# A change to a kernel

A Trainium2 kernel in raw Bass. Each change is traced through the code before it is run; then its result is given, and at the end why.

## The inputs

From the reference program:

~~~python
D_MODEL = 1024
BATCH = 1
SEQ = 256
DEPTH = 2
GRID_W = 64
CTX_LEN = 256
D_SSM = 512
SSM_GROUP = 16
N_SSM_GROUPS = D_SSM // SSM_GROUP
SSM_STATE = 64
D_CONV = 512
CONV_WIDTH = 31
CONV_PAD = CONV_WIDTH // 2
D_MIX = D_SSM + D_CONV
D_IN = D_SSM + 2 * D_CONV
D_FF = 2816
N_EXPERTS = 8
TOP_K = 2
D_FF_EXPERT = 2816
N_MOD = 6
EPS = 1e-6
DT_MIN = 1e-3
DT_MAX = 1e-1
kernel_name = "hybrid_s5_conformer_moe_dit"
~~~

The reference program's inputs, by name, type and shape:

~~~text
x: float32 [1, 256, 1024]
c: float32 [1, 1024]
ctx: float32 [1, 256, 1024]
c_ctx: float32 [1024]
w_ada: float32 [2, 1024, 6144]
b_ada: float32 [2, 6144]
g_pre_mix: float32 [2, 1024]
g_post_mix: float32 [2, 1024]
g_pre_ffn: float32 [2, 1024]
g_post_ffn: float32 [2, 1024]
w_in: float32 [2, 1024, 1536]
ssm_lam_re: float32 [2, 2, 32, 64]
ssm_lam_im: float32 [2, 2, 32, 64]
ssm_log_dt: float32 [2, 2, 32]
ssm_b_re: float32 [2, 2, 32, 64, 16]
ssm_b_im: float32 [2, 2, 32, 64, 16]
ssm_c_re: float32 [2, 2, 32, 16, 64]
ssm_c_im: float32 [2, 2, 32, 16, 64]
ssm_d: float32 [2, 512]
ssm_w_glu: float32 [2, 512, 512]
ssm_b_glu: float32 [2, 512]
conv_w: float32 [2, 31, 512]
conv_b: float32 [2, 512]
conv_ln_g: float32 [2, 512]
conv_ln_b: float32 [2, 512]
w_out: float32 [2, 1024, 1024]
ffn_w_gate: float32 [1, 1024, 2816]
ffn_w_up: float32 [1, 1024, 2816]
ffn_w_down: float32 [1, 2816, 1024]
moe_w_router: float32 [1, 1024, 8]
moe_b_router: float32 [1, 8]
moe_w_gate: float32 [1, 8, 1024, 2816]
moe_w_up: float32 [1, 8, 1024, 2816]
moe_w_down: float32 [1, 8, 2816, 1024]
~~~

## The kernel

This version passes the check below. Parts that the changes do not touch are left out, as marked.

~~~python
from contextlib import ExitStack
import concourse.bass as bass
from concourse import mybir
ALU = mybir.AluOpType
ACT = mybir.ActivationFunctionType
AX_X = mybir.AxisListType.X
F32 = mybir.dt.float32
I32 = mybir.dt.int32
U32 = mybir.dt.uint32
P = 128
HP = 64
TWO_PI = 6.283185307179586
# ... lines 13 to 18 left out
def hybrid_backbone(nc, x, c, ctx_in, c_ctx, w_ada, b_ada, g_pre_mix, g_post_mix, g_pre_ffn, g_post_ffn, w_in,
# ... lines 20 to 22 left out
    _, S, D = x.shape
    T = 2 * S
    L = w_ada.shape[0]
    KC = D // P
# ... lines 27 to 42 left out
    LAT = slice(S, T)
    ALL = slice(0, T)
    assert (S, D, L, DS, G, NS, GH, FN) == (256, 1024, 2, 512, 32, 64, 16, 22) and FE == FF
    with ExitStack() as stack:
        sems = {}
        def sem(name):
            if name not in sems:
                sems[name] = stack.enter_context(nc.semaphore(name))
            return sems[name]
        def sb(name, shape, dt=F32):
            return stack.enter_context(nc.sbuf_tensor(name, shape, dt))
        hT = sb("hT", [P, KC, T])
        aT = sb("aT", [P, KC, T])
# ... lines 56 to 60 left out
        ps = stack.enter_context(nc.psum_tensor("ps", [P, 8, 512], F32))
# ... lines 62 to 80 left out
        yE = view(0, [KC, T], "k t")
# ... lines 82 to 115 left out
        ones = sb("ones", [P, P])
        before = sb("before", [P, P])
        eyeh = sb("eyeh", [P, GH])
        eps_t = sb("eps_t", [P, 1])
# ... lines 120 to 138 left out
        sq = sb("sq", [P, 2, T])
        std = sb("std", [P, T])
        rstd = sb("rstd", [P, T])
# ... lines 142 to 144 left out
        gpre = std[:, 256:512].rearrange("p (d r q b) -> p d r q b", d=2, r=2, q=HQ)
        tS = sg[:, 0, :].rearrange("p (i d r x) -> p i d r x", i=2, d=2, r=2)
        dg = sb("dg", [P, 4, P])
        wr = sb("wr", [P, KC, NE])
        br = sb("br", [1, NE])
        lg = sb("lg", [P, 2, NE])
        top = sb("top", [P, 2, 8])
        topi = sb("topi", [P, 2, 8], U32)
        topf = sb("topf", [P, 2, 8])
        hot = sb("hot", [P, 2, 2, NE])
        gw = sb("gw", [P, 2, 4])
        gate = sb("gate", [P, 2, NE])
        mask = sb("mask", [P, 2, NE])
        key = sb("key", [P, NE])
        above = dg[:, 0, 0:NE * NE].rearrange("p (a e) -> p a e", a=NE)
        rank = sb("rank", [P, NE])
        cap = sb("cap", [P, NE])
        slot0 = sb("slot0", [P, NE])
        rel = sb("rel", [P, 2, NE])
        late = sb("late", [P, 2, NE])
        slot_of = sb("slot_of", [P, 2, NE])
        hotslot = dg[:, 1, 0:4 * NE].rearrange("p (i j e) -> p i j e", i=2, j=2)
        mine = sb("mine", [P, 2, 2])
        who = sb("who", [P, NE])
        who_i = sb("who_i", [P, NE], I32)
        most = sb("most", [P, 1])
        most_i = sb("most_i", [P, 1], I32)
        ssq = sb("ssq", [P, 2])
# ... lines 173 to 178 stand in the diff
        def table(h, qq, d):
            if qq == 0:
                return Fq[:, d]
            if h:
                v = work[:, 13824:14848] if d == 0 else aT[:, 2:4, :].rearrange("p k t -> p (k t)")
                return v.rearrange("p (r q x) -> p r q x", r=2, q=4)
            return F1[:, d]
        def quarter(l, h, qq):
            return 4 * l + 2 * h + (1 - qq if h else qq)
        ORDER = [0, PAD]
        for k in range(2, CW, 2):
            ORDER += [k] + ([k - 1 if k <= PAD else k + 1] if k < CW - 1 else [])
        assert sorted(ORDER) == list(range(CW))
        def exchanged(l, m):
            return aT[:, MC + m, LAT if l else ALL].rearrange("p (i t) -> p i t", t=S)
        xin = aT[:, :, :].rearrange("p k t -> p (k t)").rearrange("p (i n) -> p i n", i=4)
        def slot(n):
            return ring[:, (n % 3) * SLOT:(n % 3 + 1) * SLOT]
        def cols(w, a, b, at=0):
            return at, w.shape[0] // P, b - a, w[:, a:b].rearrange("(k p) n -> p k n", p=P)
        FU = FN // 2
        FH = KC // 2
        Sums = view(0, [2, 4, FH, P], "j s k m")
        Tsum = view(15872, [3, FH, 2, P], "n k i t")
        by_half = lambda v: v.rearrange("p (i h t) -> p i h t", i=2, h=2)
        B_of = aT[:].rearrange("p k (i h t) -> p k i h t", i=2, h=2)
        def T_of(n):
            return B_of[:, 0:FH, :, 1, :] if n == 3 else Tsum[:, {1: 0, 2: 1, 4: 2}[n]]
# ... lines 207 to 209 left out
        def carried(b, n):
            return sq[:, b % 2, 256 * n:256 * n + 256].rearrange("p (i t) -> p i t", i=2)
# ... lines 212 to 227 left out
        for l in range(L):
# ... lines 229 to 237 left out
            steps += [[cols(w_glu[l], 0, DS)]]
            used += [(f"glu_done{l}", MC)]
            at["out", l] = len(steps)
            steps += [[cols(w_out[l], 512 * i, 512 * i + 512)] for i in range(2)]
            used += [(f"y_done{4 * l + 1}", 4 * i + 4) for i in range(2)]
            if l == 0:
                add_unit(*UNITS[3])
                for i in range(FU):
                    at["ffn", i] = len(steps)
                    steps.append([cols(w, FF // 2 * h + P * i, FF // 2 * h + P * i + P, 2048 * j + 1024 * h)
                                  for j, w in enumerate((ffn_gate[0], ffn_up[0])) for h in range(2)])
                    used.append(("ffn_p", 14 * i + 14))
                at["down"] = len(steps)
                steps += [[cols(ffn_down[0], P * i, P * i + P)] for i in range(KC)]
                used += [("y_done3", i + 1) for i in range(KC)]
                add_unit(*UNITS[4])
        grouped = {at["glu", l]: w_glu[l] for l in range(L)}
        grouped.update({at["out", l] + i: w_out[l][:, 512 * i:512 * i + 512] for l in range(L) for i in range(2)})
        landed = []
        per_slot = [0, 0, 0]
        for n, s in enumerate(steps):
            per_slot[n % 3] += 16 * (len(s) if n not in grouped else MC + (grouped[n].shape[0] > DS))
            landed.append(per_slot[n % 3])
        def by_group(w, axis):
            if axis == 0:
                return w.rearrange("(h q a c) n -> h a q c n", h=2, a=2, c=GH)
            return w.rearrange("p (h q a c) -> p h a q c", h=2, a=2, c=GH)
        def weights(n, i=0):
            a, k, w, _ = steps[n][i]
# ... lines 267 to 272 stand in the diff
            return [(1, LAT)] if cs == LAT else [(0, slice(0, S)), (1, LAT)]
        flat_pad = apad[:].rearrange("p m i t -> p (m i t)")[:, 0:2 * D]
        ftok = flat_pad.rearrange("p (i n) -> p i n", i=2)
        CHUNK = [(0, 1024), (1024, 1024), (2048, 768)]
        NC = len(CHUNK)
        items = [(r, c) for p in range(NH) for c in range(NC) for r in (p, NH + p)]
        NI = len(items)
        def big(i):
            return items[i][0] < NH
        def heavy(i):
            return items[i][0] < NW
        def width(i):
            return CHUNK[items[i][1]][1]
        def parts(i):
            return 2 if big(i) else 1
        def piece(i, j):
            w = width(i)
            if heavy(i):
                return min(4, w // P - 4 * j), 512 * j, P, 4 * j
            if j:
                return 2, w // 2, TP * (w // 256), 4
            return w // 256, 0, P, 0
        def hidden(i):
            w = width(i)
            if heavy(i):
                return [(slice(0, P), 0, 0, w)]
            if not big(i):
                return [(slice(0, P), 0, 0, w // 2)]
            if w == 1024:
# ... lines 302 to 318 left out
        def wblock(n):
            n %= NBUF
            b = ring[:, 2048 * n:2048 * n + 2048] if n < 8 else \
                aT[:].rearrange("p k t -> p (k t)")[:, 2048 * (n - 8):2048 * (n - 8) + 2048]
# ... lines 323 to 432 left out
        def _(pool):
# ... lines 434 to 440 left out
            pool.memset(ones[:], 1.0).then_inc(n, 1)
            pool.memset(eps_t[:], EPS).then_inc(n, 1)
# ... lines 443 to 453 left out
            pool.affine_select(out=before[:], in_=ones[:], compare_op=ALU.is_gt, fill=0.0, base=0,
# ... lines 455 to 467 left out
        def _(act):
# ... lines 469 to 515 left out
                for k in range(k0, k1):
                    i = (l * MC + m) * CW + k
                    if i >= 8:
                        act.wait_ge(sem("tap_used"), i - 7)
                    act.activation(dgs[:, i % 8, :], eye2, ACT.Copy, scale=cwT[:, m, l * CW + ORDER[k]:l * CW + ORDER[k] + 1])\
                        .then_inc(sem("tap"), 1)
            def exchange(l, m):
                act.wait_ge(sem(f"gated{l}"), MC)
                for a in range(2):
                    to, fr = slice(HP * (1 - a), HP * (1 - a) + HP), slice(HP * a, HP * a + HP)
                    act.activation(exchanged(l, m)[to], apad[fr, m, l:2, PAD:PAD + S], ACT.Copy).then_inc(sem("exchanged"), 1)
            def sort_glu(l, k):
                n = at["glu", l]
                act.wait_ge(sem(f"ring_in{n % 3}"), landed[n])
                dst = sorted_glu(l)[:, k, :].rearrange("p (h a q c) -> p h a q c", h=2, a=2, c=GH)
                for h in range(2):
                    last = act.activation(dst[:, h], by_group(weights(n)[:, k, :], 1)[:, h], ACT.Copy)
                last.then_inc(sem("glu_sorted"), 1)
            def last_taps(l):
                for k in range(MC):
                    taps(l, 3, CW - MC + k, CW - MC + k + 1)
                    sort_glu(l, k)
            def vg_sig(l, m):
                act.wait_ge(sem(f"vg_done{l}"), m + 1)
                g = ps[:, 4 + m, S:T] if l else ps[:, 5 + 2 * (m % 2), :]
                act.activation(apad[:, m, l:2, PAD:PAD + S], g.rearrange("p (i t) -> p i t", t=S), ACT.Sigmoid)\
                    .then_inc(sem("vg_sig"), 1)
            def norm(n, src, ready):
# ... lines 544 to 549 stand in the diff
                    act.activation(sq[:, i % 2, cs], src(k), ACT.Square, scale=D ** -0.5).then_inc(sem("sq_ready"), 1)
                root(n)
            def root(n):
                cs = norm_cols(n)
                act.wait_ge(sem("sq_used"), KC * n + KC)
                act.activation(std[:, cs], ps[:, 6, cs], ACT.Sqrt, bias=eps_t[:, 0:1]).then_inc(sem("std_ready"), 1)
            def shift(n):
                l, i = n // 4, 3 * (n % 4 // 2)
                for k in range(KC):
                    for j, (s, cols_) in enumerate(streams(norm_cols(n))):
                        act.wait_ge(sem(f"scaled{n}"), k * len(streams(norm_cols(n))) + j + 1)
                        act.activation(aT[:, k, cols_], aT[:, k, cols_], ACT.Identity,
                                       bias=modT[:, l, KC * i + k, s:s + 1]).then_inc(sem(f"a_ready{n}"), 1)
            def conv_out(l, m):
                act.wait_ge(sem("tap_used"), (l * MC + m + 1) * CW)
                n = T - S * l
                act.activation(aT[:, MC + m, S * l:T], ps[:, 7, 0:n], ACT.Identity,
                               bias=vT[:, 72 + MC * l + m:73 + MC * l + m])
                act.activation(apad[:, m, l:2, PAD:PAD + S], ps[:, 6, 0:n].rearrange("p (i t) -> p i t", t=S), ACT.Copy)\
                    .then_inc(sem(f"conv_copied{l}"), 1)
            root(0)
            for l in range(L):
                lat = LAT if l else ALL
                n0 = 4 * l
                if l:
                    norm(n0, lambda k: hT[:, k, norm_cols(n0)], lambda k: act.wait_ge(sem("h_ready3"), k + 1))
                shift(n0)
                def copy_t1(i):
                    act.wait_ge(sem(f"u_done{l}"), i + 1)
                    act.activation(T1[:, :, i, :], ps[:, i, :].rearrange("p (g h) -> p g h", h=GH), ACT.Copy).then_inc(sem("t1_copied"), 1)
                def copy_x(h):
                    for i in range(4):
                        act.wait_ge(sem("x_done"), 4 * (2 * l + h) + i + 1)
# ... lines 583 to 598 left out
                def gelu(h):
                    act.wait_ge(sem("z_turned"), 2 * l + h + 1)
                    for a in range(2):
                        act.activation(aT[:, 2 * h + a, :].rearrange("p (b i t) -> p i b t", i=NB, t=CL),
# ... lines 603 to 650 left out
                taps(l, 1, 8, 24)
                copy_r(1, 1, R_BANKS)
                taps(l, 1, 24, CW)
                taps(l, 2, 0, 8)
                conv_out(l, 1)
                taps(l, 2, 8, CW)
                taps(l, 3, 0, 8)
                conv_out(l, 2)
                taps(l, 3, 8, CW - MC)
                last_taps(l)
                conv_out(l, 3)
                copy_yt(1)
                gelu(1)
                for m in range(MC):
                    act.wait_ge(sem("centred"), MC * l + m + 1)
                    if m >= 2:
                        act.wait_ge(sem("ln_used"), MC * l + m - 1)
                    act.activation(sq[:, m % 2, lat], aT[:, MC + m, lat], ACT.Square, scale=DS ** -0.5).then_inc(sem("ln_sq"), 1)
                act.wait_ge(sem("ln_used"), MC * l + MC)
                act.activation(std[:, lat], ps[:, 6, lat], ACT.Sqrt, bias=eps_t[:, 0:1]).then_inc(sem("ln_std"), 1)
                for m in range(MC):
                    act.wait_ge(sem(f"glu_done{l}"), m + 1)
                    if m >= 2:
                        act.wait_ge(sem("glu_used"), MC * l + m - 1)
                    act.activation(sg[:, m % 2, lat], ps[:, m, lat], ACT.Sigmoid,
                                   bias=vT[:, 64 + MC * l + m:65 + MC * l + m]).then_inc(sem("glu_sig"), 1)
                for m in range(MC):
                    act.wait_ge(sem("ln_scaled"), MC * l + m + 1)
# ... lines 679 to 685 stand in the diff
                    for b in range(2 * FU):
                        if b >= 2:
                            act.wait_ge(sem("ffn_c"), 7 * b - 7)
                        for i, n in enumerate((1, 5)):
                            act.wait_ge(sem("ffn_p"), made(b, n))
                            act.activation(carried(b, i), product(n), ACT.Copy).then_inc(sem("ffn_t"), 1)
                        if b % 2 == 0:
# ... lines 693 to 699 stand in the diff
                    .then_inc(sem("ftok_copied"), 1)
            act.wait_ge(sem("top2"), 1)
            act.activation(gw[:, :, 1:2], gw[:, :, 0:1], ACT.Exp).then_inc(sem("gate_exp"), 1)
            for i in range(4):
                act.wait_ge(sem("htok_turned"), i + 1)
                act.activation(htok[:, i // 2, 512 * (i % 2):512 * (i % 2) + 512], ps[:, i, :], ACT.Copy)\
                    .then_inc(sem("htok_copied"), 1)
            act.wait_ge(sem("gain_rows"), 1)
            act.activation(arow.rearrange("p (b n) -> p b n", b=2), ps[:, 6:8, :], ACT.Copy).then_inc(sem("arow_copied"), 1)
            def experts(ph):
                b0, t0, i0, p0 = ph * n_blocks, ph * n_parts, ph * NI, ph * NH
                for k in range(KC):
                    act.wait_ge(sem("gathered"), KC * ph + k + 1)
                    b = 2 * (k % 4)
                    act.activation(xg[:, k, :], ps[:, b:b + 2, :].rearrange("p b n -> p (b n)")[:, 0:NSLOTS], ACT.Copy)\
                        .then_inc(sem("moved"), 1)
                for i in range(4):
                    act.wait_ge(sem("gates_turned"), 5 * ph + i + 1)
                    act.activation(Gt[:, 4 * (i // 2):4 * (i // 2) + 4, P * (i % 2):P * (i % 2) + P],
                                   ps[:, i, :].rearrange("p (r s) -> p r s", r=4), ACT.Copy).then_inc(sem("moved"), 1)
                act.wait_ge(sem("gates_turned"), 5 * ph + 5)
                act.activation(Gt[:, NE:NE + NW, :].rearrange("p r (t s) -> p t r s", t=2),
                               ps[:, 4, :].rearrange("p (t r s) -> p t r s", t=2, r=NW), ACT.Copy).then_inc(sem("moved"), 1)
                def copy_turned(i):
                    for j in range(parts(i)):
                        act.wait_ge(sem("h_turned"), t0 + turned[i] - parts(i) + j + 1)
                        if i >= 2:
                            act.wait_ge(sem("block_used"), b0 + down_end[i - 2])
# ... lines 728 to 760 left out
            act.activation(who[:, 0:1], eps_t[:], ACT.Sqrt)
# ... lines 762 to 766 left out
            act.activation(rms[:], ssq[:], ACT.Sqrt, bias=eps_t[:, 0:1]).then_inc(sem("rms_ready"), 1)
        @block.tensor
        def _(pe):
            def mm(o, lhs, rhs, start=True, stop=True):
                return pe.matmul(o, lhs, rhs, start=start, stop=stop)
# ... lines 772 to 799 left out
                if l:
                    pe.wait_ge(sem("std_ready"), 3)
                for i in range(2):
                    for j in range(4):
                        last = turn(ps[:, 6 + i, P * j:P * j + P], Craw[:, i, j, :])
                    last.then_inc(sem("c_turned"), 1)
            def turn_in(l, h, qq, banks):
                n = quarter(l, h, qq)
                pe.wait_ge(sem("f_ready"), n + 1)
                if n:
                    pe.wait_ge(sem("w_copied"), 4 * n)
                for i in range(4):
                    if banks[i] in banks[0:i]:
                        pe.wait_ge(sem("w_copied"), 4 * n + 1 + banks.index(banks[i]))
                    for q in range(4):
                        last = turn(ps[:, banks[i], P * q:P * q + P], table(h, qq, i // 2)[:, i % 2, q, :])
                    last.then_inc(sem("w_turned"), 1)
            def respond(l, h, qq, banks):
                n = 4 * l + 2 * h + qq
                if n:
                    pe.wait_ge(sem("r_copied"), 4 * n)
                pe.wait_ge(sem("b_spread"), 16 * l + 16 if h else 4 * (n + 1))
                pe.wait_ge(sem("out_table"), 2 * (2 * l + h) + qq + 1)
                for d in range(2):
                    for q in range(4):
                        for r in range(2):
                            for a in range(2):
                                rows = slice(HP * a, HP * a + HP)
# ... lines 828 to 836 stand in the diff
            pe.wait_ge(sem("par"), 9)
            def modulation(n, b, bank):
                if n is None:
                    pe.wait_ge(sem("early_in"), 16)
                    w = early
                else:
                    step_in(n)
                    w = weights(n)
                w = w.rearrange("p k (m j r) -> p k j m r", j=4, r=32)
                for i in range(2):
                    for j in range(4):
                        last = mm(ps[32 * j:32 * j + 32, bank, :], sc[:, 2 * b + i, :], w[:, i, j],
                                  b == 0 and i == 0, b == BLOCKS - 1 and i == 1)
                last.then_inc(sem("ada_done"), 1)
            pe.wait_ge(sem("x_copied"), KC)
            modulation(at["ada", 0, 0, 0], 0, 7)
            norm(0)
            for b in range(1, BLOCKS):
                modulation(at["ada", 0, 0, b] if b < BLOCKS - 1 else None, b, 7)
            pe.wait_ge(sem("mod"), 1)
            placed = {(0, 0): {9: (0, 1, 0), 12: (0, 1, 1), 20: (0, 1, 2), 30: (0, 1, 3)},
                      (0, 1): {20: (0, 2, 0), 30: (0, 2, 1)}, (0, 2): {20: (0, 2, 2), 30: (0, 2, 3)},
                      (1, 0): {20: (1, 2, 0), 30: (1, 2, 1)}, (1, 1): {12: (1, 2, 2), 30: (1, 2, 3)}}
            def conv(l, m, k0=0, k1=CW):
                if k0 == 0:
                    pe.wait_ge(sem(f"gated{l}"), MC)
                    if m:
                        pe.wait_ge(sem(f"conv_copied{l}"), m)
                rows = [slice(HP * a, HP * a + HP) for a in range(2)]
                even, odd = [ps[:, b, 0:T - S * l].rearrange("p (i t) -> p i t", t=S) for b in (7, 6)]
                for s in range(k0, k1):
                    k, i = ORDER[s], (l * MC + m) * CW + s
                    pe.wait_ge(sem("tap"), i + 1)
                    if k % 2 == 0:
                        for a in range(2):
                            last = mm(even[rows[a]], dgs[rows[a], i % 8, :], apad[rows[a], m, l:2, k:k + S], k == 0, k == CW - 1)
                    else:
# ... lines 874 to 876 left out
                        for a in range(2):
                            last = mm(odd[rows[1 - a], :, lo:hi], dgs[rows[a], i % 8, :],
# ... lines 879 to 883 left out
            def strassen_in():
                def make(b, n, lhs, rhs):
                    if b == 0 and n >= 4:
                        pe.wait_ge(sem("ffn_tokens"), {5: 1, 6: 2, 7: 3, 4: 4}[n])
                    if b:
                        taken = {2: 1, 6: 2, 3: 3, 7: 5, 4: 7}
                        pe.wait_ge(*(sem("ffn_c"), 7 * b - 7 + taken[n]) if n in taken else
                                   (sem("ffn_t"), 2 * b - 2 + (1, 5).index(n) + 1))
                    for k in range(FH):
                        if b == 0 and n <= 2:
                            pe.wait_ge(sem("a_ready2"), 2 * (k if n == 1 else FH + k) + 2)
                        last = mm(product(n), lhs(k), rhs(k), k == 0, k == FH - 1)
                    last.then_inc(sem("ffn_p"), 1)
                for b in range(2 * FU):
                    i, j = b // 2, b % 2
                    if j == 0:
                        step_in(at["ffn", i])
                    a1, a2 = weights(at["ffn", i], 2 * j), weights(at["ffn", i], 2 * j + 1)
                    s1, s2, s3, s4 = [Sums[:, j, n] for n in range(4)]
                    make(b, 1, lambda k: a1[:, k, :], lambda k: B_of[:, k, :, 0, :])
                    pe.wait_ge(sem("ffn_s"), 4 * b + 1)
                    make(b, 5, lambda k: s1[:, k, :], lambda k: T_of(1)[:, k])
                    make(b, 2, lambda k: a1[:, FH + k, :], lambda k: B_of[:, FH + k, :, 0, :])
                    pe.wait_ge(sem("ffn_s"), 4 * b + 4)
                    make(b, 6, lambda k: s2[:, k, :], lambda k: T_of(2)[:, k])
                    make(b, 3, lambda k: s4[:, k, :], lambda k: B_of[:, FH + k, :, 1, :])
                    make(b, 7, lambda k: s3[:, k, :], lambda k: T_of(3)[:, k])
                    make(b, 4, lambda k: a2[:, FH + k, :], lambda k: T_of(4)[:, k])
            def project(n, w_at, width, rhs, ready, nk, cs, between=None):
                for m in range(KC):
                    if m * P % width == 0:
# ... lines 915 to 920 stand in the diff
                            ready(k)
                        last = mm(ps[:, m % 4, cs], w[:, k, m * P % width:m * P % width + P], rhs(k), k == 0, k == nk - 1)
                    last.then_inc(sem(f"y_done{n}"), 1)
                    if between and m == 2:
                        between()
            for l in range(L):
                lat = LAT if l else ALL
                n0 = 4 * l
                if l:
                    norm(n0)
                    for b in range(2, BLOCKS):
                        modulation(at["ada", 1, 1, b], b, 7)
                n_in = at["in", l]
                def project_u(i):
                    w = weights(n_in)
                    for k in range(KC):
                        if i == 0:
                            pe.wait_ge(sem(f"a_ready{n0}"), 2 * k + 2)
                        last = mm(ps[:, i, :], aT[:, k, i:T:4], w[:, k, :], k == 0, k == KC - 1)
                    last.then_inc(sem(f"u_done{l}"), 1)
                def turn_u(i):
                    if i < 4:
                        pe.wait_ge(sem("t1_copied"), 4 * l + 4)
                    else:
                        pe.wait_ge(sem(f"u_copied{l}"), i - 3)
                    for g in range(4):
                        last = turn(ps[0:HP, i % 4, P * g:P * g + P], T1[:, 4 * i + g].rearrange("p i h -> p (i h)"))
                    last.then_inc(sem("u_turned"), 1)
                def project_vg(m, parts=(0, 1)):
                    for i in parts:
# ... lines 951 to 955 left out
                        for k in range(KC):
                            last = mm(o, w[:, k, P * m:P * m + P], aT[:, k, lat], k == 0, k == KC - 1)
                    if 1 in parts:
                        last.then_inc(sem(f"vg_done{l}"), 1)
                def states(h):
                    pe.wait_ge(sem(f"u_copied{l}"), 8)
                    pe.wait_ge(sem("w_copied"), 8 * (2 * l + h + 1))
                    for i in range(4):
                        for q in range(HQ):
                            for a in range(2):
                                last = mm(ps[HP * a:HP * a + HP, i, NJ * q:NJ * q + NJ],
                                          Wst[:, i // 2, i % 2, q, HP * a:HP * a + HP], U[:, 2 * (HQ * h + q) + a, :])
                        last.then_inc(sem("x_done"), 1)
                def outputs(h):
# ... lines 970 to 973 left out
                    for b in range(2):
                        for qi in range(4):
# ... lines 976 to 978 left out
                            for a in range(2):
                                mm(o[a], U[:, 2 * (HQ * h + q) + a, :], K[:, b, a, qi, :], True, False)
                            for d in range(2):
                                lo = GH * (1 - d)
                                for r in range(2):
                                    for a in range(2):
                                        last = mm(o[a], Pst[rows[a], d, r, q, :], E[rows[a], d, r, q, lo:lo + P],
# ... lines 986 to 1046 left out
                    for i in range(4, 8):
                        turn_u(i)
                    pe.wait_ge(sem("w_copied"), 24)
                    respond(l, 0, 0, range(4, 8))
                    states(0)
                    pe.wait_ge(sem("r_copied"), 20)
                    project_vg(0)
                    pe.wait_ge(sem("x_states"), 12)
                    respond(l, 0, 1, range(0, 4))
                    for m in range(1, MC):
                        project_vg(m)
                second_half()
                pe.wait_ge(sem("conv_summed"), MC * (l + 1))
                for m in range(MC):
                    last = mm(ps[:, 7, lat], ones[:], aT[:, MC + m, lat], m == 0, m == MC - 1)
                last.then_inc(sem("ln_sum"), 1)
                turn_y(1)
                pe.wait_ge(sem(f"z_ready{l}"), MC)
                pe.wait_ge(sem("glu_sorted"), MC * (l + 1))
                w = sorted_glu(l)
                for m in range(MC):
                    for k in range(MC):
                        last = mm(ps[:, m, lat], w[:, k, P * m:P * m + P], aT[:, k, lat], k == 0, k == MC - 1)
                    last.then_inc(sem(f"glu_done{l}"), 1)
                    if m == 1:
                        for j in range(MC):
                            pe.wait_ge(sem("ln_sq"), MC * l + j + 1)
                            mm(ps[:, 6, lat], ones[:], sq[:, j % 2, lat], j == 0, j == MC - 1).then_inc(sem("ln_used"), 1)
# ... lines 1075 to 1081 stand in the diff
                norm(n0 + 2)
                if l == 0:
                    for b in range(2, BLOCKS):
                        modulation(at["ada", 1, 0, b], b, 7)
                    strassen_in()
                    def tables():
                        pe.wait_ge(sem("mod"), 4)
# ... lines 1089 to 1095 stand in the diff
            for tt in range(2):
                tok = slice(S + P * tt, S + P * tt + P)
                for k in range(KC):
                    if tt == 0:
                        pe.wait_ge(sem("a_ready6"), k + 1)
                    mm(ps[:, 4, NE * tt:NE * tt + NE], aT[:, k, tok], wr[:, k, :], k == 0, False)
                last = mm(ps[:, 4, NE * tt:NE * tt + NE], ones[0:1, :], br[:], False, True)
            last.then_inc(sem("logits"), 1)
            for i in range(4):
                for k in range(4):
                    last = turn(ps[:, i, P * k:P * k + P], aT[:, 4 * (i % 2) + k, S + P * (i // 2):S + P * (i // 2) + P])
                last.then_inc(sem("ftok_turned"), 1)
            pe.wait_ge(sem("gain_diag"), KC)
            pe.wait_ge(sem("std_ready"), 7)
            for k in range(KC):
                last = mm(ps[:, 6 + k // 4, P * (k % 4):P * (k % 4) + P], ones[:], dgA[:, k, :])
            last.then_inc(sem("gain_rows"), 1)
            pe.wait_ge(sem("masked"), 2)
            mm(ps[:, 5, 0:NE], before[:], mask[:, 0], True, True)
            mm(ps[:, 5, NE:2 * NE], before[:], mask[:, 1], True, False)
            mm(ps[:, 5, NE:2 * NE], ones[:], mask[:, 0], False, True)
            mm(ps[:, 5, 2 * NE:3 * NE], ones[:], mask[:, 0], True, False)
            mm(ps[:, 5, 2 * NE:3 * NE], ones[:], mask[:, 1], False, True).then_inc(sem("counted"), 1)
            for i in range(4):
                pe.wait_ge(sem("ftok_copied"), i + 1)
                for k in range(4):
                    last = turn(ps[:, i, P * k:P * k + P], hT[:, 4 * (i % 2) + k, S + P * (i // 2):S + P * (i // 2) + P])
                last.then_inc(sem("htok_turned"), 1)
            def experts(ph):
# ... lines 1125 to 1132 left out
                for k in range(KC):
# ... lines 1134 to 1136 left out
                    for lo, hi in ((0, 512), (512, NSLOTS)):
                        for tt in range(2):
                            last = mm(ps[:, b + lo // 512, 0:hi - lo], ftok[:, tt, P * k:P * k + P], Sel[:, tt, lo:hi], tt == 0, tt == 1)
# ... lines 1140 to 1161 left out
                def project_in(n, i, bank, between):
                    r, w = items[i][0], width(i)
                    for d in range(KC // 2):
                        pe.wait_ge(sem(f"block_in{n % NBUF}"), 16 * (n // NBUF + 1))
                        b = wblock(n)
                        for j in range(2):
                            k = 2 * d + j
                            if heavy(i):
                                lhs = xg[:, k, P * r:P * r + P]
                                mm(ps[:, bank, :], lhs, b[:, j, 0:512], k == 0, k == KC - 1)
                                last = mm(ps[:, bank + 1, 0:w - 512], lhs, b[:, j, 512:w], k == 0, k == KC - 1)
                            else:
                                lhs = xg[:, k, SLOT0[r]:SLOT0[r] + HP]
                                for g in range(2):
                                    last = mm(ps[HP * g:HP * g + HP, bank, 0:w // 2], lhs,
                                              b[:, j, w // 2 * g:w // 2 * g + w // 2], k == 0, k == KC - 1)
                                if big(i):
                                    lhs = xg[:, k, SLOT0[r] + HP:SLOT0[r + 1]]
                                    for g in range(w // 256):
                                        last = mm(ps[TP * g:TP * g + TP, bank + 1, 0:256], lhs,
# ... lines 1182 to 1186 left out
                def project_out(n, i):
# ... lines 1188 to 1191 left out
                    for d in range(w // 256):
                        pe.wait_ge(sem(f"block_in{n % NBUF}"), 16 * (n // NBUF + 1))
                        b = wblock(n)
                        for j in range(2):
# ... lines 1196 to 1198 left out
                            for g in range(2):
                                if heavy(i):
                                    last = mm(ps[:, 5 + g, :], hTs[:, i % 2, t, :], b[:, j, 512 * g:512 * g + 512], first, end)
                                else:
                                    last = mm(ps[HP * g:HP * g + HP, 5 if big(i) else 7, :], hTs[:, i % 2, u, HP * h:HP * h + HP],
                                              b[:, j, 512 * g:512 * g + 512], first, end)
                            if big(i) and not heavy(i):
                                for g in range(4):
                                    last = mm(ps[TP * g:TP * g + TP, 6, 0:256], hTs[:, i % 2, 4 + t % 2, TP * (t // 2):TP * (t // 2) + TP],
# ... lines 1208 to 1211 left out
                def spread(p, q, bank):
# ... lines 1213 to 1219 left out
                    if p < NW:
                        mm(o, Gt[:, p, tok], yH[:, 512 * g:512 * g + 512], True, False)
                        mm(o, Gt[half, NH + p, tok], yL[half, :], False, True).then_inc(sem("spread"), 1)
                        return
                    mm(o, Gt[half, p, tok], yH[half, 0:512], True, False)
                    mm(o, Gt[half, NE + p - NW, tok], yB[half, :], False, False)
                    mm(o, Gt[half, NH + p, tok], yL[half, :], False, True).then_inc(sem("spread"), 1)
# ... lines 1227 to 1256 left out
        def _(dve):
# ... lines 1258 to 1305 left out
            for k in range(KC):
                dve.wait_ge(sem("x_copied"), k + 1)
                if k >= 2:
                    dve.wait_ge(sem("sq_used"), k - 1)
                stt(sq[:, k % 2, :], hT[:, k, :], 1.0 / D, hT[:, k, :], ALU.mult, ALU.mult).then_inc(sem("sq_ready"), 1)
# ... lines 1311 to 1423 left out
            def out_table(l, h):
                n = 4 * (CL + 1) * GH
                t0 = 15872 if l else 8704
                t = [b.rearrange("p i t -> p (i t)")[:, 0:n] for b in (sg[:], sq[:])] if h else \
                    [work[:, t0:t0 + n], work[:, t0 + n:t0 + 2 * n]]
                done = 0
                for b in range(2):
# ... lines 1431 to 1444 left out
                    ts_(tick[:], eps_t[:], 0.0, None, ALU.mult).then_inc(sem("out_table"), 1)
            def in_table(l, h, qq):
                if h:
                    dve.wait_ge(sem(f"k_in{qq}"), 16 * 15 * (2 * l + 1))
                elif l:
# ... lines 1450 to 1452 left out
                for d in range(2):
# ... lines 1454 to 1461 left out
                    done = cmul(o, u, v, (std[:], rstd[:]))
                need(done)
                ts_(tick[:], eps_t[:], 0.0, None, ALU.mult).then_inc(sem("f_ready"), 1)
# ... lines 1465 to 1471 left out
                g0 = 2 * (HQ * h + 4 * qq)
                dd = dT[:, l, g0:g0 + 8].rearrange("p (q a h) -> p a q h", a=2, h=1).broadcast_to([P, 2, 4, GH])
                ey = eyeh[:].rearrange("p (a q h) -> p a q h", a=1, q=1).broadcast_to([P, 2, 4, GH])
                link(tt_(t, ey, dd, ALU.mult))
                tt_(diag, diag, t, ALU.add).then_inc(sem("r_ready"), 1)
            def norm(n):
                cs = norm_cols(n)
                dve.wait_ge(sem("std_ready"), n + 1)
                link(dve.reciprocal(rstd[:, cs], std[:, cs]))
            def scale(n):
                if n:
                    norm(n)
                for k in range(KC):
                    for s, cs in streams(norm_cols(n)):
                        stt(aT[:, k, cs], hT[:, k, cs], amp[:, n // 4, n % 4, k, s:s + 1], rstd[:, cs], ALU.mult, ALU.mult)\
                            .then_inc(sem(f"scaled{n}"), 1)
            def add_back(n, y):
                norm(n)
                ss = streams(norm_cols(n))
                for k in range(KC):
                    for s, cs in ss:
                        stt(y(k, cs), y(k, cs), amp[:, n // 4, n % 4, k, s:s + 1], rstd[:, cs], ALU.mult, ALU.mult)\
                            .then_inc(sem(f"y_scaled{n}"), 1)
                    if k:
                        dve.wait_ge(sem(f"y_scaled{n}"), len(ss) * k)
                        cs = norm_cols(n)
                        tt_(hT[:, k - 1, cs], hT[:, k - 1, cs], y(k - 1, cs), ALU.add).then_inc(sem(f"h_ready{n}"), 1)
                dve.wait_ge(sem(f"y_scaled{n}"), len(ss) * KC)
# ... lines 1500 to 1508 stand in the diff
                qs = slice(HQ * h, HQ * h + HQ)
                def coef(table, r):
                    v = table[:].rearrange("p r (l d q) -> p r l d q", l=L, d=2)[:, r, l, :, qs]
                    return v.rearrange("p d (q b) -> p d q b", b=1)
                kre = rowsT[:, 0:2 * NJ].rearrange("p (d q b) -> p d q b", d=2, b=NB)
                kim = rowsT[:, 2 * NJ:6 * NJ].rearrange("p (d r q b) -> p d r q b", d=2, r=2, b=NB)
                shape = [P, 2, HQ, NB]
                mark(dve.tensor_copy(kre, coef(a1, 0).broadcast_to(shape)))
                for r in range(2):
                    done = mark(dve.tensor_copy(kim[:, :, r], coef(a1s, r).broadcast_to(shape)))
                kre = kre.rearrange("p d (r q) b -> p d r (q b)", r=1).broadcast_to([P, 2, 2, NJ])
                kim = kim.rearrange("p d r q b -> p d r (q b)")
                at_step = lambda s: X[:, :, :, s].rearrange("p d r q b -> p d r (q b)")
                t = [tS[:, i] for i in range(2)]
                dve.wait_ge(sem("x_states"), 4 * (2 * l + h) + 4)
                for s in range(1, NB):
                    need(done)
                    a = mark(tt_(t[0], at_step(s - 1), kre, ALU.mult))
                    b = mark(tt_(t[1], at_step(s - 1)[:, :, ::-1], kim, ALU.mult))
                    need(a)
                    done = mark(tt_(at_step(s), at_step(s), t[0], ALU.add))
                    need(done)
                    done = mark(tt_(at_step(s), at_step(s), t[1], ALU.add))
                    if within and s == 5:
                        within()
                need(done)
                perm = gcar.rearrange("p b d r q -> p d r q b")
                ends = X[:, :, :, NB - 1]
# ... lines 1537 to 1558 left out
                prods = [v.rearrange("p (q i b) -> p q i b", q=HQ, b=NB) for v in (sq[:, 0], sq[:, 1], sg[:, 1], rstd[:])]
# ... lines 1560 to 1577 left out
                ts_(tick[:], eps_t[:], 0.0, None, ALU.mult).then_inc(sem("p_ready"), 1)
            for l in range(L):
                lat = LAT if l else ALL
                n0 = 4 * l
                if l == 0:
                    norm(0)
                    modulate(0, 0, 7, rowsT)
                scale(n0)
                dve.wait_ge(sem(f"scaled{n0}"), KC * 2)
# ... lines 1587 to 1629 left out
                link(ts_(rstd[:, lat], ps[:, 7, lat], 1.0 / DS, None, ALU.mult))
                for m in range(MC):
                    tt_(aT[:, MC + m, lat], aT[:, MC + m, lat], rstd[:, lat], ALU.subtract).then_inc(sem("centred"), 1)
                dve.wait_ge(sem("ln_std"), l + 1)
                dve.wait_ge(sem("centred"), MC * l + MC)
                link(dve.reciprocal(rstd[:, lat], std[:, lat]))
                for m in range(MC):
                    tt_(aT[:, MC + m, lat], aT[:, MC + m, lat], rstd[:, lat], ALU.mult).then_inc(sem("ln_scaled"), 1)
                for m in range(MC):
                    dve.wait_ge(sem("glu_sig"), MC * l + m + 1)
                    tt_(GO[:, m, lat], aT[:, m, lat], sg[:, m % 2, lat], ALU.mult).then_inc(sem("glu_used"), 1)
                dve.wait_ge(sem("glu_used"), MC * l + MC)
                ts_(tick[:], eps_t[:], 0.0, None, ALU.mult).then_inc(sem("go_ready"), 1)
                copy_y(n0 + 1, lambda k, cs: yE[:, k, cs])
                add_back(n0 + 1, lambda k, cs: yE[:, k, cs])
                dve.wait_ge(sem(f"h_ready{n0 + 1}"), KC)
                scale(n0 + 2)
                if l == 0:
# ... lines 1648 to 1711 left out
                    copy_y(3, lambda k, cs: aT[:, k, cs], tables)
                    add_back(3, lambda k, cs: aT[:, k, cs])
# ... lines 1714 to 1835 left out
            ts_(tick[:], eps_t[:], 0.0, None, ALU.mult).then_inc(sem("summed"), 1)
# ... lines 1837 to 1870 left out
~~~

## The check

Each version is built for the chip and then run in the instruction-level simulator with its race detector on. The run must end, and the outputs must be finite and agree with the reference within bounds. A version can fail by a data race, a semaphore race, a deadlock, NaN or inf, wrong values, a read of memory that it has not written, or a refusal by the build. The simulator fills memory that was never written with NaN and refuses most reads of bytes that still belong to an earlier tile.

## Change 1, to the kernel above

~~~diff
--- before.py
+++ after.py
@@ -173,6 +173,7 @@
         rms = sb("rms", [P, 2])
         rrms = sb("rrms", [P, 2])
         tick = sb("tick", [P, 1])
+        root_tick = sb("root_tick", [P, 1])
         rowsT = spare[:, 3200:3712]
         eye2 = spare[:, 3712:3776]
         dgs = dg[:].rearrange("p a (b x) -> p (a b) x", b=2)
@@ -267,6 +268,7 @@
             return slot(n)[:, a:a + k * w].rearrange("p (k w) -> p k w", k=k)
         def sorted_glu(l):
             return slot(at["glu", l])[:, MC * DS:2 * MC * DS].rearrange("p (k w) -> p k w", k=MC)
+        POST = (1, 3, 5)
         def norm_cols(n):
             return LAT if n > 4 else ALL
         def streams(cs):
@@ -544,6 +546,8 @@
                 cs = norm_cols(n)
                 for k in range(KC):
                     i = KC * n + k
+                    if n in POST and k == KC - 1:
+                        act.activation(root_tick[:], eps_t[:], ACT.Sqrt)
                     ready(k)
                     if i >= 2:
                         act.wait_ge(sem("sq_used"), i - 1)
@@ -679,7 +683,7 @@
                     act.activation(aT[:, MC + m, lat], aT[:, MC + m, lat], ACT.Silu,
                                    scale=vT[:, 80 + MC * l + m:81 + MC * l + m],
                                    bias=vT[:, 88 + MC * l + m:89 + MC * l + m]).then_inc(sem("cv_ready"), 1)
-                norm(n0 + 1, lambda k: yE[:, k, lat], lambda k: act.wait_ge(sem(f"y_copied{n0 + 1}"), k + 1))
+                norm(n0 + 1, lambda k: ps[:, k % 4, lat], lambda k: act.wait_ge(sem(f"y_done{n0 + 1}"), k + 1))
                 norm(n0 + 2, lambda k: hT[:, k, lat], lambda k: act.wait_ge(sem(f"h_ready{n0 + 1}"), k + 1))
                 shift(n0 + 2)
                 if l == 0:
@@ -693,7 +697,7 @@
                             for i, n in enumerate((4, 7)):
                                 act.wait_ge(sem("ffn_c"), 7 * b + n)
                                 act.activation(sg[:, i, :], sg[:, i, :], ACT.Silu).then_inc(sem("ffn_silu"), 1)
-                    norm(3, lambda k: aT[:, k, :], lambda k: act.wait_ge(sem("y_copied3"), k + 1))
+                    norm(3, lambda k: ps[:, k % 4, :], lambda k: act.wait_ge(sem("y_done3"), k + 1))
             for i in range(4):
                 act.wait_ge(sem("ftok_turned"), i + 1)
                 act.activation(ftok[:, i // 2, 512 * (i % 2):512 * (i % 2) + 512], ps[:, i, :], ACT.Copy)\
@@ -828,9 +832,15 @@
                                 last = mm(ps[:, banks[2 * d + a], P * q:P * q + P], table(h, qq, d)[rows, r, q, :],
                                           E[rows, d, r, 4 * qq + q, GH * d:GH * d + P], start=r == 0, stop=r == 1)
                     last.then_inc(sem("r_done"), 2)
-            def norm(n, ks=range(KC)):
+            def norm_summed(n):
                 cs = norm_cols(n)
-                for k in ks:
+                pe.wait_ge(sem("sq_used"), KC * n + KC - 1)
+                mm(ps[:, 6, cs], ones[:], rstd[:, cs], True, False)
+                pe.wait_ge(sem("sq_ready"), KC * n + KC)
+                mm(ps[:, 6, cs], ones[:], sq[:, (KC - 1) % 2, cs], False, True).then_inc(sem("sq_used"), 1)
+            def norm(n):
+                cs = norm_cols(n)
+                for k in range(KC):
                     pe.wait_ge(sem("sq_ready"), KC * n + k + 1)
                     mm(ps[:, 6, cs], ones[:], sq[:, (KC * n + k) % 2, cs], k == 0, k == KC - 1).then_inc(sem("sq_used"), 1)
             pe.wait_ge(sem("silu_c"), 1)
@@ -915,6 +925,7 @@
                         step_in(w_at + m * P // width)
                     if m >= 4:
                         pe.wait_ge(sem(f"y_copied{n}"), m - 3)
+                        pe.wait_ge(sem("sq_ready"), KC * n + m - 3)
                     w = weights(w_at + m * P // width)
                     for k in range(nk):
                         if m == 0:
@@ -1075,7 +1086,7 @@
                 pe.wait_ge(sem("go_ready"), l + 1)
                 project(n0 + 1, at["out", l], 512, lambda k: GO[:, k, lat] if k < MC else aT[:, k, lat],
                         lambda k: pe.wait_ge(sem("cv_ready"), MC * l + k - MC + 1) if k >= MC else None, KC, lat)
-                norm(n0 + 1)
+                norm_summed(n0 + 1)
                 if l == 0:
                     for b in range(2):
                         modulation(at["ada", 1, 0, b], b, 7)
@@ -1089,7 +1100,7 @@
                         turn_c(1)
                     pe.wait_ge(sem("hid_ready"), FN)
                     project(3, at["down"], P, lambda k: hid[:, k, :], lambda k: None, FN, ALL, tables)
-                    norm(3)
+                    norm_summed(3)
                     for b in range(2):
                         modulation(at["ada", 1, 1, b], b, 7)
             pe.wait_ge(sem("router_in"), 32)
@@ -1500,9 +1511,17 @@
                 cs = norm_cols(n)
                 tt_(hT[:, KC - 1, cs], hT[:, KC - 1, cs], y(KC - 1, cs), ALU.add).then_inc(sem(f"h_ready{n}"), 1)
             def copy_y(n, y, between=None):
+                cs = norm_cols(n)
                 for m in range(KC):
                     dve.wait_ge(sem(f"y_done{n}"), m + 1)
-                    dve.tensor_copy(y(m, norm_cols(n)), ps[:, m % 4, norm_cols(n)]).then_inc(sem(f"y_copied{n}"), 1)
+                    dve.tensor_copy(y(m, cs), ps[:, m % 4, cs]).then_inc(sem(f"y_copied{n}"), 1)
+                    if m == 1:
+                        dve.wait_ge(sem("sq_ready"), KC * n + 2)
+                        tt_(rstd[:, cs], sq[:, 0, cs], sq[:, 1, cs], ALU.add).then_inc(sem("sq_used"), 2)
+                    elif 1 < m < KC - 1:
+                        dve.wait_ge(sem("sq_ready"), KC * n + m + 1)
+                        dve.wait_ge(sem("sq_used"), KC * n + m)
+                        tt_(rstd[:, cs], rstd[:, cs], sq[:, m % 2, cs], ALU.add).then_inc(sem("sq_used"), 1)
                     if between:
                         between(m)
             def recur(l, h, within=None, after=None):
~~~

### Trace

1. The diff, hunk by hunk.
- `root_tick`, a new SBUF tensor `[P, 1]`, 4 bytes a partition.
- `POST = (1, 3, 5)`, a Python tuple.
- ACT `norm`: at `k == KC - 1` of norms 1, 3 and 5, a Sqrt of `eps_t` into `root_tick`.
- ACT call of `norm(n0 + 1)`: source `yE[:, k, lat]` becomes `ps[:, k % 4, lat]`, wait `y_copied` becomes `y_done`.
- ACT `norm(3)`: source `aT[:, k, :]` becomes `ps[:, k % 4, :]`, same swap of wait.
- PE: `norm_summed`, two matmuls into bank 6, from `rstd` and `sq[:, 1]`; `norm` loses its `ks` argument.
- PE `project`: an added wait on `sq_ready` for `m >= 4`.
- PE: `norm_summed(n0 + 1)` and `norm_summed(3)` replace `norm`.
- DVE `copy_y`: sums of `sq` into `rstd`, raising `sq_used`.

2. The count of `sq_used`. Old norms raise it 8 times on PE. For n in POST, DVE raises 2 at m = 1, then 1 for each of m = 2..6, giving 7, and PE's second matmul gives 8. `root(n)` waits for `KC * n + KC`, for n = 1 the value 16. The totals of later norms stay as they were.

3. Can ACT overwrite a `sq` half before it is added? Take n = 1.
- k = 0: i = 8, needs 7. k = 1: i = 9, needs 8. Both are met by norm 0.
- k = 2: needs 9; after the m = 1 add the value is 10, so both halves have been read.
- k = 3: needs 10, same add. Half 1 was read by it.
- k = 4: needs 11, given by m = 2, which read half 0.
- k = 7: i = 15, needs 14 = 8 + 2 + 4, given by m = 5, which read half 1.
From k = 2 on, each wait names the add that read the half being replaced.

4. Does DVE read its own `rstd` too early? The Trainium skill says a same-engine read-after-write needs a semaphore. m = 2 waits `sq_used` 8n + 2, which only the completed m = 1 add reaches. m = 6 waits 8n + 6, from m = 5. PE waits `KC * n + KC - 1`, 8n + 7, from m = 6. The chain holds.

5. Two engines raise `sq_used`: can increments of either meet one wait? PE's increment follows its wait for 8n + 7, so it cannot come before DVE's last. DVE's first for n = 1 follows `sq_ready` 10 and `y_done1` 2; PE issued all of norm 0 long before those and ACT's `root(0)` waited for value 8. The next norm's increments on PE follow `h_ready`, which follows `std_ready`. The writers alternate under order.

6. Is any cycle of waits formed? PE at m = 4 waits `y_copied` 1 and `sq_ready` 8n + 1. ACT at k = 0 needs `y_done` 1 and an old `sq_used`. At m = 6 PE waits `sq_ready` 8n + 3; ACT k = 2 needs `y_done` 3 and the m = 1 add, which needs `y_done` 2 and `sq_ready` 8n + 2. At m = 7, `sq_ready` 8n + 4 needs `y_done` 4 and the same add. After the loop, DVE m = 6 needs `sq_ready` 8n + 7, ACT k = 6 needs 8n + 5 of `sq_used`, given by m = 4. Nothing waits forward. At PE m = 2 of norm 3 `tables` waits `mod` 4; DVE's own copies and adds up to m = 2 need of PE and ACT only `y_done3` 3 and `sq_ready` 27, both reachable before that wait.

7. PSUM write after read. Bank m % 4 is rewritten at m = 4..7 after both `y_copied` m - 3 and `sq_ready` 8n + m - 3, so both readers of the old tile are done. After the project, `norm_summed` waits `sq_ready` 8n + 8 but no longer implies `y_copied` 8. Does PE then write bank 3 under DVE's last copy? The next PE work is `modulation(..., 7)` and `norm`, whose first wait rests on `h_ready{n}`, issued by DVE after all eight copies. That gap is closed.

8. Bank 6. For n = 1 its last reader is the `ln_std` Sqrt; `project` waits `cv_ready`, raised later by ACT. For n = 3 `turn_c(1)` writes banks 6 and 7 at m = 2; formerly PE reached bank 6 after `y_copied3` 4 and `sq_ready`; now it waits also for DVE's m = 6 add, which is later. First matmul has start True, second False; nothing else enters bank 6 between.

9. Stale users of `sq` now that ACT starts at `y_done`, not `y_copied`. For n = 1, `y_done1` needs `go_ready`, which DVE raises after its earlier work, and ACT waited `ln_used` for PE's reads. For n = 3 `carried` lives in `sq`; `y_done3` needs `hid_ready` FN, raised by the DVE work that consumes the products. The raising lines are left out.

10. `rstd` as accumulator. Before: for n = 1 its reads feed `ln_scaled` and are followed by `go_ready`. After: `norm(n)` rewrites `rstd` only after `std_ready` n + 1, which follows PE's last increment, hence PE's read. During: for n = 3, `between(m)` runs DVE `tables` between the adds. `in_table` uses `(std[:], rstd[:])` as scratch, so would a call of it there destroy the sum? The body of DVE `tables` is left out. `out_table(1, 0)` takes its scratch from `work` at 15872, so that one would be harmless. Unresolved by the printed lines.

11. ACT and DVE read the same bank: `act.activation(sq..., ps[:, k % 4, ...])` and `dve.tensor_copy(y(m, cs), ps[:, m % 4, cs])` both start on `y_done` m + 1, and nothing orders them. The Trainium skill (PSUM) says two engines on one bank and quadrant collide on the chip, reads against reads included. The check runs in a simulator with a race detector; two reads cannot change each other's bytes. Whether its bank-conflict test covers two readers is not shown, so this stays a real hazard on silicon and a possible finding here.

12. `root_tick` has no reader; its three writes are all on ACT with waits on other engines between. `eps_t` is already read by `root(0)`. Square from PSUM by ACT and fp32 adds of SBUF by DVE are legal; `rstd` and `sq` are fp32 `[P, T]` operands for matmul, 512 columns, one bank. For n = 5 `lat` and `norm_cols` both give LAT, so columns agree. For n = 3 both are ALL.

13. Arithmetic: the sum of squares over k = 0..6 in `rstd` and k = 7 in `sq[:, 1]`, each multiplied by `ones`, equals the former eight-term sum up to rounding.

14. Weighing. Counts, order and reuse close on every printed line. Two matters stay open: scratch use of `rstd` inside the unseen `tables` (wrong values), and the unordered pair of reads of one PSUM bank (a bank conflict, met first at norm 1). The riskiest new access that closes is ACT's direct read of `ps[:, k % 4]`, protected from overwriting by `pe.wait_ge(sem("sq_ready"), KC * n + m - 3)`. The forecast is a pass, with a bank conflict as the foremost alternative.

Verdict before the run: it passes the check (chance of passing: 66 in 100).

### Result

The version failed with a data race.

~~~text
PsumBankConflict: PSUM bank conflict (core 0): Activation READ(ps) and the earlier DVE READ(ps) both use PSUM bank 0, partitions 0-31, and nothing orders them: the earlier instruction is DVE instruction #503 and engine Activation is only synchronized with DVE instructions through #502.
Prior Instruction I-14340 : DVE TensorCopy wait:S[y_done1]>=1 out=[dt.float32@work_set:[[18944, 128], [1, 512]]] in=[dt.float32@ps_set:[[4096, 128], [1, 512]]]  update:S[y_copied1]++1
Current Instruction I-3682 : ACT Activation wait:S[sq_used]>=7 out=[dt.float32@sq_set:[[1024, 128], [1, 512]]] in=[dt.float32@ps_set:[[4096, 128], [1, 512]], 0, 0.03125, 0] func=ActivationFunctionType.Square  update:S[sq_ready]++1
~~~

## Trying a fix

Step 11 found it: `act.activation` reading `ps[:, k % 4, lat]` is I-3682, which waits only for `sq_used` 7; `dve.tensor_copy` is I-14340, waiting for `y_done1` 1. Both read bank 0, unordered. `copy_y` must wait for `sq_ready`, which orders all banks for norms 1, 3 and 5.

~~~diff
--- before.py
+++ after.py
@@ -1515,10 +1515,9 @@
                 for m in range(KC):
                     dve.wait_ge(sem(f"y_done{n}"), m + 1)
+                    dve.wait_ge(sem("sq_ready"), KC * n + m + 1)
                     dve.tensor_copy(y(m, cs), ps[:, m % 4, cs]).then_inc(sem(f"y_copied{n}"), 1)
                     if m == 1:
-                        dve.wait_ge(sem("sq_ready"), KC * n + 2)
                         tt_(rstd[:, cs], sq[:, 0, cs], sq[:, 1, cs], ALU.add).then_inc(sem("sq_used"), 2)
                     elif 1 < m < KC - 1:
-                        dve.wait_ge(sem("sq_ready"), KC * n + m + 1)
                         dve.wait_ge(sem("sq_used"), KC * n + m)
                         tt_(rstd[:, cs], rstd[:, cs], sq[:, m % 2, cs], ALU.add).then_inc(sem("sq_used"), 1)
~~~

Each copy now follows the Square that reads the same bank, while ACT still starts at `y_done`. No cycle forms: Square k needs `sq_used` 8n + k - 1, given by adds before copy k, and PE's reuse needs only results four tiles back. Copy 7 waits for Square 7, which needs the m = 5 add. The remaining risk is the unprinted DVE `tables`, which may use `rstd` as scratch during norm 3. Chance of passing: 80 in 100.

The patched version passed the check.

The run confirms that the patch cures the conflict in the check; it was not run on a chip. It gives up the overlap of each Square with its own copy. Two sentences of the try need correcting. I-3682 does not wait "only for `sq_used` 7": `act.wait_ge(sem(f"y_done{n0 + 1}"), k + 1)` stands before it. Squares 0 and 1 get their `sq_used` from the earlier norm, not from "adds before copy k".

## Why change 1 failed

The rule is in the Trainium skill's PSUM page: ScalarE and VectorE accesses to one bank and quadrant must be ordered, reads against reads included. Before the change ACT read the SBUF copy after `y_copied`, so DVE's PSUM read had always ended.

A chip would be harmed (not run): the page measured `PSUM_COLLISION`, status 1004, and mostly wrong data for such a pair of reads when they overlap.

The trace in hindsight. Step 11 found the exact pair and cited the right rule, then weakened it with "two reads cannot change each other's bytes". The PSUM page says that colliding readers mostly get wrong data. It also left open whether the check covers two readers; the run shows that it does. Step 14 then ranked a pair with no order between its reads below a pass.

Step 7 holds for PE's rewrite but says nothing of the order of the two readers against each other. The recounts in steps 2, 3, 4 and 6 hold, and so does step 8's account of the old order.

Step 10's question about `rstd` names no confirmed fault: the patched version keeps the same sums and `between(m)`, and it passed.

To carry over. When a change moves an engine's read from an SBUF copy to the PSUM source, look for a wait between that engine and the one making the copy. A shared wait on the matmul does not order the two readers against each other, and on trn2 ScalarE and VectorE reads of one bank and quadrant collide when they overlap in time.
